# A change to a kernel

A Trainium2 kernel in Tile. Each change is traced through the code before it is run; then its result is given, and at the end why.

## The reference

~~~python
import math
import jax, jax.numpy as jnp
from jax import lax
import numpy as np
D_MODEL = 1024
BATCH = 1
SEQ = 1024
DEPTH = 2
N_MIXERS = 2
EXPAND = 2
E = EXPAND * D_MODEL
A_HEADS = 4
A_DH = E // A_HEADS
A_CONV = 4
QKV_BLOCK = 4
CHUNK = 64
B_CONV = 3
PLE_DIM = 256
N_A = (DEPTH + 1) // 2
N_B = DEPTH // 2
ALPHA = (2.0 * DEPTH) ** 0.25
BETA = (8.0 * DEPTH) ** -0.25
LN_EPS = 1e-5
GN_EPS = 1e-6
kernel_name = "hybrid_mlstm_shortconv_deepnorm"
def _layer_norm(x, g, b):
    xf = x.astype(jnp.float32)
    mu = jnp.mean(xf, axis=-1, keepdims=True)
    var = jnp.mean(jnp.square(xf - mu), axis=-1, keepdims=True)
    y = (xf - mu) * lax.rsqrt(var + LN_EPS) * g.astype(jnp.float32) + b.astype(jnp.float32)
    return y.astype(x.dtype)
def _causal_dwconv(u, w):
    K = w.shape[0]
    return lax.conv_general_dilated(
        u, w[:, None, :].astype(u.dtype), window_strides=(1,), padding=[(K - 1, 0)],
        dimension_numbers=("NWC", "WIO", "NWC"), feature_group_count=u.shape[-1])
def _blockdiag(u, w):
    g, blk, _ = w.shape
    ub = u.reshape(u.shape[:-1] + (g, blk))
    return jnp.einsum("bsgi,gio->bsgo", ub, w.astype(u.dtype)).reshape(u.shape)
def _mlstm_cell(q, k, v, i_pre, f_pre):
    Bsz, S, _ = q.shape
    nc = S // CHUNK
    def heads(t):
        return t.astype(jnp.float32).reshape(Bsz, nc, CHUNK, A_HEADS, A_DH).transpose(1, 0, 3, 2, 4)
    def gates(t):
        return t.astype(jnp.float32).reshape(Bsz, nc, CHUNK, A_HEADS).transpose(1, 0, 3, 2)
    qh = heads(q)
    kh = heads(k) * (A_DH ** -0.5)
    vh = heads(v)
    ig = gates(i_pre)
    lf = jax.nn.log_sigmoid(gates(f_pre))
    causal = jnp.tril(jnp.ones((CHUNK, CHUNK), dtype=bool))
    def body(carry, xs):
        C, n, m = carry
        qc, kc, vc, igc, lfc = xs
        a = jnp.cumsum(lfc, axis=-1)
        Dm = a[..., :, None] - a[..., None, :] + igc[..., None, :]
        Dm = jnp.where(causal, Dm, -jnp.inf)
        g = a + m[..., None]
        mj = jnp.maximum(g, jnp.max(Dm, axis=-1))
        sc = jnp.einsum("bhjd,bhsd->bhjs", qc, kc) * jnp.exp(Dm - mj[..., None])
        inter = jnp.exp(g - mj)
        num = jnp.einsum("bhjs,bhsd->bhjd", sc, vc) \
            + inter[..., None] * jnp.einsum("bhjk,bhvk->bhjv", qc, C)
        den = jnp.sum(sc, axis=-1) + inter * jnp.einsum("bhjk,bhk->bhj", qc, n)
        h = num / jnp.maximum(jnp.abs(den), jnp.exp(-mj))[..., None]
        aL = a[..., -1]
        ws = aL[..., None] - a + igc
        m_new = jnp.maximum(aL + m, jnp.max(ws, axis=-1))
        decay = jnp.exp(ws - m_new[..., None])
        carry_scale = jnp.exp(aL + m - m_new)
        C_new = carry_scale[..., None, None] * C + jnp.einsum("bhsv,bhsk->bhvk", vc * decay[..., None], kc)
        n_new = carry_scale[..., None] * n + jnp.einsum("bhs,bhsk->bhk", decay, kc)
        return (C_new, n_new, m_new), h
    init = (jnp.zeros((Bsz, A_HEADS, A_DH, A_DH), jnp.float32),
            jnp.zeros((Bsz, A_HEADS, A_DH), jnp.float32),
            jnp.zeros((Bsz, A_HEADS), jnp.float32))
    _, hs = lax.scan(body, init, (qh, kh, vh, ig, lf))
    return hs.transpose(1, 0, 3, 2, 4).reshape(Bsz, S, A_HEADS, A_DH)
def _mlstm_branch(x, w_in, conv_w, conv_b, w_q, w_k, w_v, b_i, b_f, gn_w, skip, w_out):
    Bsz, S, _ = x.shape
    proj = x @ w_in.astype(x.dtype)
    xm, o_pre, z, gts = jnp.split(proj, [E, 2 * E, 3 * E], axis=-1)
    i_pre = gts[..., :A_HEADS] + b_i.astype(x.dtype)
    f_pre = gts[..., A_HEADS:] + b_f.astype(x.dtype)
    xc = jax.nn.silu(_causal_dwconv(xm, conv_w) + conv_b.astype(x.dtype))
    q = _blockdiag(xc, w_q)
    k = _blockdiag(xc, w_k)
    v = _blockdiag(xm, w_v)
    h = _mlstm_cell(q, k, v, i_pre, f_pre)
    mu = jnp.mean(h, axis=-1, keepdims=True)
    var = jnp.mean(jnp.square(h - mu), axis=-1, keepdims=True)
    hn = ((h - mu) * lax.rsqrt(var + GN_EPS)).reshape(Bsz, S, E) * gn_w.astype(jnp.float32)
    y = (jax.nn.sigmoid(o_pre.astype(jnp.float32)) * hn
         + skip.astype(jnp.float32) * xc.astype(jnp.float32)) * jax.nn.silu(z.astype(jnp.float32))
    return y.astype(x.dtype) @ w_out.astype(x.dtype)
def _shortconv_branch(x, w_in, conv_w, w_out):
    proj = x @ w_in.astype(x.dtype)
    bg, cg, hx, z = jnp.split(proj, 4, axis=-1)
    u = _causal_dwconv(cg * hx, conv_w)
    y = jax.nn.silu(z) * bg * u
    return y @ w_out.astype(x.dtype)
def setup_inputs(seed: int = 0) -> dict:
    key = jax.random.key(seed)
    ks = jax.random.split(key, 24)
    nrm = jax.random.normal
    f32 = jnp.float32
    return {
        "x": nrm(ks[0], (BATCH, SEQ, D_MODEL), f32),
        "p": nrm(ks[1], (DEPTH, BATCH, SEQ, PLE_DIM), f32),
        "a_w_in": nrm(ks[2], (N_A, D_MODEL, 3 * E + 2 * A_HEADS), f32) * D_MODEL ** -0.5,
        "a_conv_w": nrm(ks[3], (N_A, A_CONV, E), f32) * A_CONV ** -0.5,
        "a_conv_b": 0.01 * nrm(ks[4], (N_A, E), f32),
        "a_w_q": nrm(ks[5], (N_A, E // QKV_BLOCK, QKV_BLOCK, QKV_BLOCK), f32) * QKV_BLOCK ** -0.5,
        "a_w_k": nrm(ks[6], (N_A, E // QKV_BLOCK, QKV_BLOCK, QKV_BLOCK), f32) * QKV_BLOCK ** -0.5,
        "a_w_v": nrm(ks[7], (N_A, E // QKV_BLOCK, QKV_BLOCK, QKV_BLOCK), f32) * QKV_BLOCK ** -0.5,
        "a_b_i": 0.1 * nrm(ks[8], (N_A, A_HEADS), f32),
        "a_b_f": jnp.linspace(3.0, 6.0, A_HEADS, dtype=f32)[None, :] + 0.1 * nrm(ks[9], (N_A, A_HEADS), f32),
        "a_gn_w": 1.0 + 0.02 * nrm(ks[10], (N_A, E), f32),
        "a_skip": 1.0 + 0.02 * nrm(ks[11], (N_A, E), f32),
        "a_w_out": nrm(ks[12], (N_A, E, D_MODEL), f32) * (E ** -0.5) * BETA,
        "b_w_in": nrm(ks[13], (N_B, D_MODEL, 4 * E), f32) * D_MODEL ** -0.5,
        "b_conv_w": nrm(ks[14], (N_B, B_CONV, E), f32) * B_CONV ** -0.5,
        "b_w_out": nrm(ks[15], (N_B, E, D_MODEL), f32) * (E ** -0.5) * BETA,
        "ln_g": 1.0 + 0.02 * nrm(ks[16], (DEPTH, D_MODEL), f32),
        "ln_b": 0.02 * nrm(ks[17], (DEPTH, D_MODEL), f32),
        "ple_w": nrm(ks[18], (DEPTH, PLE_DIM, D_MODEL), f32) * PLE_DIM ** -0.5,
        "ple_gate_w": nrm(ks[19], (DEPTH, D_MODEL, D_MODEL), f32) * D_MODEL ** -0.5,
    }
def reference(x, p, a_w_in, a_conv_w, a_conv_b, a_w_q, a_w_k, a_w_v, a_b_i, a_b_f, a_gn_w,
              a_skip, a_w_out, b_w_in, b_conv_w, b_w_out, ln_g, ln_b, ple_w, ple_gate_w):
    for i in range(DEPTH):
        j = i // N_MIXERS
        if i % N_MIXERS == 0:
            y = _mlstm_branch(x, a_w_in[j], a_conv_w[j], a_conv_b[j], a_w_q[j], a_w_k[j], a_w_v[j],
                              a_b_i[j], a_b_f[j], a_gn_w[j], a_skip[j], a_w_out[j])
        else:
            y = _shortconv_branch(x, b_w_in[j], b_conv_w[j], b_w_out[j])
        x = _layer_norm(ALPHA * x + y, ln_g[i], ln_b[i])
        gate = jax.nn.sigmoid(x @ ple_gate_w[i].astype(x.dtype))
        x = x + gate * (p[i].astype(x.dtype) @ ple_w[i].astype(x.dtype))
    return x
_drawn_inputs = setup_inputs
def setup_inputs(seed=0):
    import zlib
    import numpy as np
    out = dict(_drawn_inputs(seed))
    spreads = {}
    factors = {'a_conv_b': 8.0, 'a_b_i': 64.0, 'a_gn_w': 47.093, 'a_skip': 43.168}
    for name, (base, spread) in spreads.items():
        noise = np.random.default_rng([zlib.crc32(name.encode()), seed]).standard_normal(out[name].shape)
        drawn = base * np.exp(spread * noise) if base else spread * noise
        out[name] = __import__('jax').numpy.asarray(drawn.astype(out[name].dtype))
    for name, factor in factors.items():
        out[name] = (out[name] * factor).astype(out[name].dtype)
    return out
~~~

## The kernel

This version passes the check below. Parts that the changes do not touch are left out, as marked.

~~~python
import math
from contextlib import ExitStack
import concourse.bass as bass
import concourse.tile as tile
from concourse import mybir
from concourse._compat import with_exitstack
F32 = mybir.dt.float32
F32R = mybir.dt.float32r
AF = mybir.ActivationFunctionType
ALU = mybir.AluOpType
P = 128
HALF = 512
SEQ = 1024
DM = 1024
E = 2048
HEADS = 4
CTH = 4
ALPHA = 4.0 ** 0.25
LN_EPS = 1e-5
GN_EPS = 1e-6
FAR = 1.0e30
SLOTS = 98
WARM = 10
GATE_WAITS = (1, 2, 3)
EARLY = "XXXOXO"
PACE = 2.6
SETTLE = 3
AHEAD = {"load": 4, "split": 2}
LATE = {"load": 4, "split": 2}
@with_exitstack
def trunk(ctx: ExitStack, tc: tile.TileContext, I, out: bass.AP):
    nc = tc.nc
    cp = ctx.enter_context(tc.tile_pool(name="const", bufs=1))
    sl = ctx.enter_context(tc.tile_pool(name="slots", bufs=SLOTS))
    sm = ctx.enter_context(tc.tile_pool(name="small", bufs=4))
    ps = ctx.enter_context(tc.tile_pool(name="psum", bufs=8, space=bass.MemoryType.PSUM))
    dr = ctx.enter_context(tc.tile_pool(name="scratch", bufs=1, space=bass.MemoryType.DRAM))
    count = [0]
    part = ["a"]
    def slot(dt=F32):
        count[0] += 1
        return sl.tile([P, HALF], dt, tag="s", name=f"{part[0]}_{count[0]}")
    def bank(dt=F32):
        count[0] += 1
        return ps.tile([P, HALF], dt, tag="p", name=f"P{part[0]}_{count[0]}")
    def small(shape, tag):
        count[0] += 1
        return sm.tile(shape, F32, tag=tag, name=f"{tag}{count[0]}")
    def const(shape, name):
        return cp.tile(shape, F32, name=name)
    mm = nc.tensor.matmul
    def split(src, hi_on, lo_on):
        hi, lo = slot(F32R), slot(F32R)
        if hi_on == "act":
            nc.scalar.copy(hi, src)
        else:
            nc.vector.tensor_copy(hi, src)
        (nc.vector if lo_on == "dve" else nc.gpsimd).tensor_tensor(
            out=lo, in0=src, in1=hi.bitcast(F32), op=ALU.subtract)
        return hi, lo
    def cols(j, n=P):
        return slice(j * n, (j + 1) * n)
    def three(acc, lhs, rhs, first, last):
        (lh, ll), (rh, rl) = lhs, rhs
        mm(acc, lh, rh, start=first, stop=False)
        mm(acc, lh, rl, start=False, stop=False)
        mm(acc, ll, rh, start=False, stop=last)
    xcdram = dr.tile([16, 2, P, HALF], F32, name="xcdram")
    ydram = dr.tile([16, 2, P, HALF], F32, name="ydram")
    mdram = dr.tile([32, P], F32, name="mdram")
    x2dram = dr.tile([8, 2, P, HALF], F32, name="x2dram")
    stream = []
    WA, WB = I["wa"], I["wb"]
    for h in range(HEADS):
        nx, no = 0, 0
        for what in EARLY + "O" * (CTH - EARLY.count("O")):
            if what == "X":
                stream += [("wx", WA[CTH * h + nx, j]) for j in range(2)]
                nx += 1
            else:
                for n in (1, 2):
                    stream += [("wa", WA[16 * n + CTH * h + no, j]) for j in range(2)]
                no += 1
    for h in range(2):
        for c in range(2):
            for k in range(16):
                if c == 0:
                    stream.append(("ya", ydram[k, h]))
                stream.append(("woa", I["woa"][cols(k), cols(c, HALF)]))
    for h in range(2):
        for c in range(8):
            stream += [("wga", I["wga"][c, j]) for j in range(2)]
    for c in range(16):
        for n in (1, 2, 3, 0):
            stream += [("wb", WB[16 * n + c, j]) for j in range(2)]
    for h in range(2):
        for c in range(2):
            for k in range(16):
                stream.append(("wob", I["wob"][cols(k), cols(c, HALF)]))
    for h in range(2):
        for c in range(8):
            stream += [("wgb", I["wgb"][c, j]) for j in range(2)]
    raws, splits = {}, {}
    pos = {"raw": 0, "split": 0, "take": 0}
    ahead = {"load": 4, "split": 2}
    def fetch_one(i):
        if i not in raws:
            raws[i] = slot()
            nc.sync.dma_start(raws[i], stream[i][1])
    def split_one(i):
        fetch_one(i)
        if i not in splits:
            splits[i] = split(raws[i], "act", "dve")
            raws[i] = None
    def prepare(n):
        while pos["split"] < min(pos["take"] + n, len(stream)):
            split_one(pos["split"])
            pos["split"] += 1
    def fetch(n):
        while pos["raw"] < min(pos["take"] + n, len(stream)):
            fetch_one(pos["raw"])
            pos["raw"] += 1
    def take(kind):
        i = pos["take"]
        assert stream[i][0] == kind, (stream[i][0], kind)
        prepare(1 + ahead["split"])
        pos["take"] += 1
        fetch(ahead["load"])
        got = splits[i]
        splits[i] = None
        return got
    def take2(kind):
        return [take(kind), take(kind)]
    def step(gen, n=1):
        return all([next(gen, "end") != "end" for _ in range(n)])
    def drain(gen):
        for _ in gen:
            pass
    xsplit = [[None] * 2 for _ in range(8)]
    def load_x(k, h):
        raw = slot()
        nc.sync.dma_start(raw, I["xt"][cols(k), cols(h, HALF)])
        xsplit[k][h] = split(raw, "act", "dve")
    part[0] = "start"
    warm = cp.tile([P, HALF], mybir.dt.bfloat16, name="warm")
    nc.vector.memset(warm, 0.0)
    acc = bank()
    for n in range(WARM):
        mm(acc, warm[:, :P], warm, start=(n == 0), stop=(n == WARM - 1))
    split_one(0)
    load_x(0, 0)
    split_one(2)
    for k in (1, 2, 3):
        load_x(k, 0)
    split_one(1)
    load_x(4, 0)
    split_one(3)
    for k in (5, 6, 7):
        load_x(k, 0)
    pos["split"] = 4
    cpack = const([P, sum(n for _, n in PACK)], "cpack")
    gpack = slot()[:, :320]
    where = {}
    for key, n in PACK:
        o = sum(m for _, m in PACK[:len(where)])
        where[key] = cpack[:, o:o + n]
    ident, mask = where["ident"], where["mask"]
    convw = where["convw"].rearrange("p (a b) -> p a b", b=4)
    wv = where["wv"].rearrange("p (a b c) -> p a b c", b=4, c=4)
    bconvw = where["bconvw"].rearrange("p (a b) -> p a b", b=3)
    convb, gnw, skip = (where[k] for k in ("convb", "gnw", "skip"))
    lng, lnb = (where[k].rearrange("p (a b) -> p a b", b=8) for k in ("lng", "lnb"))
# ... lines 173 to 175 left out
    for k in range(8):
        load_x(k, 1)
        if k == 3:
            nc.sync.dma_start(cpack, I["cpack"])
            nc.sync.dma_start(gpack, I["gpack"])
    ones = const([P, P], "ones")
    nc.gpsimd.memset(ones, 1.0)
    mhalf = const([P, 4], "mhalf")
    nc.gpsimd.memset(mhalf, -0.5)
    identr = cp.tile([P, P], F32R, name="identr")
    mean = cp.tile([P, P], F32R, name="mean")
    onesr = cp.tile([P, P], F32R, name="onesr")
    qk = const([P, 4, 4, 4], "qk")
    wghl = cp.tile([P, 8, 16], F32R, name="wghl")
    def prepare_constants():
        nc.vector.tensor_copy(identr, ident)
        nc.vector.tensor_copy(onesr, ones)
        nc.vector.tensor_scalar(out=mean, in0=ones, scalar1=1.0 / DM, scalar2=None, op0=ALU.mult)
        prod = slot()[:, :256].rearrange("p (h a b c) -> p h a b c", h=4, b=4, c=4)
        for hd in range(HEADS):
            nc.vector.tensor_tensor(out=prod[:, hd], in0=wq[:, hd].unsqueeze(2).to_broadcast([P, 4, 4, 4]),
                                    in1=wk[:, hd].unsqueeze(1).to_broadcast([P, 4, 4, 4]), op=ALU.mult)
            nc.vector.tensor_reduce(out=qk[:, hd], in_=prod[:, hd], axis=mybir.AxisListType.X, op=ALU.add)
        nc.vector.tensor_scalar(out=qk, in0=qk, scalar1=512.0 ** -0.5, scalar2=None, op0=ALU.mult)
        nc.vector.tensor_copy(wghl[:, :, 0:8], wgt)
        nc.vector.tensor_tensor(out=wghl[:, :, 8:16], in0=wgt, in1=wghl[:, :, 0:8].bitcast(F32), op=ALU.subtract)
    def in_groups(ws, rhs, h, mid=None):
        accs = [bank() for _ in ws]
        for k in range(8):
            if k == 4 and mid is not None:
                mid()
            for acc, w in zip(accs, ws):
                hi, lo = w[k // 4]
                three(acc, (hi[:, cols(k % 4)], lo[:, cols(k % 4)]), rhs[k][h], k == 0, k == 7)
        return accs
    def in_group(w, rhs, h, mid=None):
        return in_groups([w], rhs, h, mid)[0]
    def transposed(parts):
        got = []
        for n in range(2):
            tp = bank(F32R)
            for j in range(4):
                nc.tensor.transpose(tp[:, cols(j)], parts[j][n], identr)
            got.append(tp.bitcast(F32))
        return got
    G = {}
    def gates():
        grow = [slot()[:16, :], slot()[:16, :]]
        for h in range(2):
            acc = bank()[:16, :]
            for k in range(8):
                for n in range(2):
                    mm(acc, wghl[:, k, :], xsplit[k][h][n], start=(k == 0 and n == 0), stop=(k == 7 and n == 1))
            nc.scalar.activation(grow[h], acc, AF.Identity, bias=where["bif"][:16, 0:1])
        yield
        gp = bank()
        for t in range(8):
            nc.tensor.transpose(gp[:, t * 16:(t + 1) * 16], grow[t // 4][:, cols(t % 4)], ident[:16, :16])
        gpv = gp[:, :128].rearrange("p (t g) -> p t g", g=16)
        gt = const([P, 8, 8], "gt")
        nc.vector.tensor_copy(gt, gpv[:, :, 0:8])
        nc.vector.tensor_tensor(out=gt, in0=gt, in1=gpv[:, :, 8:16], op=ALU.add)
        gi, gf = gt[:, :, 0:4], gt[:, :, 4:8]
        shp = [P, 8, 4]
        nabs, e1, u, lf = (const(shp, n) for n in ("nabs", "e1", "u1", "lf"))
        nc.vector.scalar_tensor_tensor(out=nabs, in0=gf, scalar=-1.0, in1=gf, op0=ALU.mult, op1=ALU.min)
        nc.scalar.activation(e1, nabs, AF.Exp)
        nc.vector.tensor_scalar(out=u, in0=e1, scalar1=1.0, scalar2=None, op0=ALU.add)
        ln = const(shp, "ln")
        nc.scalar.activation(ln, u, AF.Ln)
        du = const(shp, "du")
        nc.vector.scalar_tensor_tensor(out=du, in0=u, scalar=-1.0, in1=e1, op0=ALU.add, op1=ALU.subtract)
        nc.vector.reciprocal(u, u)
        nc.vector.tensor_tensor(out=du, in0=du, in1=u, op=ALU.mult)
        nc.vector.tensor_tensor(out=ln, in0=ln, in1=du, op=ALU.subtract)
        nc.vector.scalar_tensor_tensor(out=lf, in0=gf, scalar=0.0, in1=ln, op0=ALU.min, op1=ALU.subtract)
        yield
        ap_ = bank()
        lf2 = lf.rearrange("p t h -> p (t h)")
        mm(ap_[:, 0:32], triu, lf2, start=True, stop=True)
        mm(ap_[:, 32:64], ones, lf2, start=True, stop=True)
        at = const([P, 2, 8, 4], "at")
        nc.vector.tensor_copy(at.rearrange("p a t h -> p (a t h)"), ap_[:, :64])
        aloc, tot = at[:, 0], at[:, 1]
        b = const(shp, "bs")
        nc.vector.tensor_tensor(out=b, in0=gi, in1=aloc, op=ALU.subtract)
        yield
        bp = bank()
        nc.tensor.transpose(bp[:32, :P], b.rearrange("p t h -> p (t h)"), ident)
        br = slot()[:32, :P]
# ... lines 266 to 268 left out
        yield
        clp = bank()
        mm(clp[:, :32], cm[:, P - 1:P].to_broadcast([32, P]), ident[:32, :32], start=True, stop=True)
        cl = const([P, 8, 4], "cl")
        nc.vector.tensor_copy(cl.rearrange("p t h -> p (t h)"), clp[:, :32])
        mst = const([P, 8, 4], "mst")
        nc.vector.memset(mst[:, 0, :], 0.0)
        for h in range(HEADS):
            nc.vector.tensor_tensor_scan(out=mst[:, 1:8, h], data0=cl[:, 0:7, h], data1=tot[:, 0:7, h],
                                         initial=0.0, op0=ALU.max, op1=ALU.add)
        ws = const(shp, "ws")
        nc.vector.tensor_tensor(out=ws, in0=b, in1=tot, op=ALU.add)
        et = const([P, 8, 8, 4], "et")
        for j in range(1, 8):
            if j >= 2:
                nc.vector.tensor_tensor(out=et[:, j, 0:j - 1, :], in0=et[:, j - 1, 0:j - 1, :],
                                        in1=tot[:, j - 1:j, :].to_broadcast([P, j - 1, 4]), op=ALU.add)
            nc.vector.tensor_copy(et[:, j, j - 1, :], ws[:, j - 1, :])
        yield
# ... lines 288 to 301 left out
        nc.scalar.activation(expnm, mj, AF.Exp, scale=-1.0)
        G.update(b=b, et=et, expnm=expnm)
    def taps(dst, src, before, weights, n):
        for d in range(1, n):
            tap = weights[:, n - 1 - d:n - d]
            nc.vector.scalar_tensor_tensor(out=dst[:, d:], in0=src[:, :HALF - d], scalar=tap,
                                           in1=dst[:, d:], op0=ALU.mult, op1=ALU.add)
            if before is not None:
                nc.vector.scalar_tensor_tensor(out=dst[:, :d], in0=before[:, HALF - d:], scalar=tap,
                                               in1=dst[:, :d], op0=ALU.mult, op1=ALU.add)
    for hd in range(HEADS):
# ... lines 313 to 316 left out
        qt = [[None] * 4 for _ in range(2)]
        def mix(dst, c, src, w):
            for o in range(4):
                if c == 0:
                    dst[o] = slot()
                    nc.vector.tensor_scalar(out=dst[o], in0=src, scalar1=w[:, c, o:o + 1], scalar2=None, op0=ALU.mult)
                else:
                    nc.vector.scalar_tensor_tensor(out=dst[o], in0=src, scalar=w[:, c, o:o + 1], in1=dst[o],
                                                   op0=ALU.mult, op1=ALU.add)
# ... lines 326 to 354 left out
        def advance():
            gen = work.pop(0)
            cost = next(gen, None)
            if cost is not None:
                work.insert(min(1, len(work)), gen)
            return cost or 0.0
        def tick():
            credit[0] = min(credit[0], 0.0) + PACE
            while work and credit[0] > 0:
                credit[0] -= advance()
        def start_conv(c, h, acc):
            cv = conv(c, h, acc)
            next(cv)
            work.append(cv)
        side = gates() if hd == 0 else iter(())
        place = [0]
        def between():
            if place[0] not in GATE_WAITS:
                step(side)
            place[0] += 1
            tick()
# ... lines 376 to 391 left out
        def queries(h):
            q = []
            for o in range(4):
                q.append(split(qt[h][o], "act", "dve"))
                qt[h][o] = None
                if o % 2:
                    yield 1.2
            state[h] = q, maxima(h), slot()
        def maxima(h):
            m = slot()
            src = mdram.rearrange("(t h) p -> h t p", h=HEADS)[hd, 4 * h:4 * h + 4, :]
            nc.sync.dma_start(m.rearrange("p (t c) -> p t c", c=P), src.unsqueeze(0).to_broadcast([P, 4, P]))
            return m
# ... lines 405 to 417 left out
        def scores(h, s, q):
            lo = P * max(s - 4 * h, 0)
            acc = bank()
            for c in range(CTH):
                xh, xl = xc[c][s // 4]
                three(acc[:, lo:], (xh[:, cols(s % 4)], xl[:, cols(s % 4)]),
                      (q[c][0][:, lo:], q[c][1][:, lo:]), c == 0, c == CTH - 1)
            return acc
        def weigh(h, s, sc, d, pacc):
            lo = P * max(s - 4 * h, 0)
            nc.vector.tensor_tensor(out=d[:, lo:], in0=sc[:, lo:], in1=d[:, lo:], op=ALU.mult)
            ph, pl = slot(F32R), slot(F32R)
            nc.scalar.copy(ph[:, lo:], d[:, lo:])
            nc.vector.tensor_tensor(out=pl[:, lo:], in0=d[:, lo:], in1=ph[:, lo:].bitcast(F32), op=ALU.subtract)
            if s == 0:
                nc.gpsimd.tensor_copy(pacc, d)
            else:
                nc.gpsimd.tensor_tensor(out=pacc[:, lo:], in0=pacc[:, lo:], in1=d[:, lo:], op=ALU.add)
            return ph, pl
        hnt = [[None] * 4 for _ in range(2)]
        def close(num, j, mv):
            x = slot()
            nc.scalar.copy(x, num[j])
            num[j] = x
            st = small([P, 6], "st")
            nc.vector.bn_stats(st, x)
            nc.vector.bn_aggr(mv[:, j, :], st)
# ... lines 445 to 481 left out
        def lead():
            h, s = items[len(pend)]
            q, m, pacc = state[h]
            d = decay(h, s, m)
            sc = scores(h, s, q)
            pend.append(weigh(h, s, sc, d, pacc))
        def project_gates(c, mid):
            wo = take2("wa")
            wz = take2("wa")
            for h in range(2):
# ... lines 492 to 499 left out
                mid()
        def apply_gates(c, h, so, sz):
            ct = CTH * hd + c
            x = slot()
            nc.sync.dma_start(x, xcdram[ct, h])
            nc.vector.scalar_tensor_tensor(out=so, in0=hnt[h][c], scalar=gnw[:, ct:ct + 1], in1=so,
                                           op0=ALU.mult, op1=ALU.mult)
            nc.vector.scalar_tensor_tensor(out=so, in0=x, scalar=skip[:, ct:ct + 1], in1=so,
                                           op0=ALU.mult, op1=ALU.add)
            nc.vector.tensor_tensor(out=sz, in0=sz, in1=so, op=ALU.mult)
            nc.sync.dma_start(ydram[ct, h], sz)
# ... lines 511 to 527 left out
        for what in EARLY[nx:]:
            if what == "X":
# ... lines 530 to 536 left out
                if nx == CTH:
                    work += [finish_values(0), queries(0), queries(1)]
            else:
                part[0] = "oz"
                if no == EARLY.count("O") - 1:
                    ahead.update(load=0, split=0)
                project_gates(no, between)
                no += 1
        while work:
            advance()
        drain(side)
        part[0] = "at"
        work += [finish_values(1)]
# ... lines 550 to 552 left out
        num = None
        side = iter(())
        for i, (h, s) in enumerate(items):
            if i >= 3:
                tick()
            while i == 7 and work:
                advance()
            if len(pend) < len(items):
                lead()
            if s == 0:
                num = [bank() for _ in range(4)]
                mv = small([P, 4, 2], "mv")
            ph, pl = pend[i]
            pend[i] = None
            for j in range(max(s - 4 * h, 0), 4):
                three(num[j], (ph[:, cols(j)], pl[:, cols(j)]), v[s], s == 0, s == 4 * h + j)
            if s >= 4 * h:
                close(num, s - 4 * h, mv)
            if i >= 4:
                step(side)
            if i == 7:
                ahead.update(LATE)
                fetch(3)
            if i >= 9:
                prepare(i - 8)
            if s == 4 * h + 3:
                drain(side)
                side = norm(h, num, state[h][2], mv)
        part[0] = "oz"
        if hd == HEADS - 1:
            ahead.update(load=16, split=3)
        def settle():
            if not step(side) and held:
                apply_gates(*held.pop(0))
        for c in range(no, CTH):
            project_gates(c, settle)
        drain(side)
        for item in held:
            apply_gates(*item)
    def summed(total, x):
        if not total:
            total.append(x)
        elif len(total) == 1:
            total.append(slot())
            nc.gpsimd.tensor_tensor(out=total[1], in0=total[0], in1=x, op=ALU.add)
        else:
            nc.gpsimd.tensor_tensor(out=total[1], in0=total[1], in1=x, op=ALU.add)
    def project(h, ysp, wkind, residual, r, total):
        ysplit = [None] * 16
        for c in range(2):
            res = []
            acc = [bank() for _ in range(4)]
            for k in range(16):
                if c == 0:
                    ysplit[k] = ysp(k)
                wh, wl = take(wkind)
                if k == 8:
                    for t in range(4):
                        x = slot()
                        nc.sync.dma_start(x, residual(4 * c + t, h))
                        res.append(x)
                for t in range(4):
                    three(acc[t], (wh[:, cols(t)], wl[:, cols(t)]), ysplit[k], k == 0, k == 15)
                if c == 1:
                    ysplit[k] = None
                yield
            for t in range(4):
                nc.vector.scalar_tensor_tensor(out=res[t], in0=res[t], scalar=ALPHA, in1=acc[t],
                                               op0=ALU.mult, op1=ALU.add)
                r.append(res[t])
                summed(total, res[t])
    def summed_rows(stationary, x):
        parts = split(x, "act", "dve")
        yield
        acc = bank()
        for n in range(2):
            mm(acc, stationary, parts[n], start=(n == 0), stop=(n == 1))
        return acc
    def layer_norm(layer, h, r, total, x, xs):
        mu = yield from summed_rows(mean, total[1])
        squares = []
        for k in range(8):
            nc.vector.tensor_tensor(out=r[k], in0=r[k], in1=mu, op=ALU.subtract)
            sq = slot()
            nc.scalar.activation(sq, r[k], AF.Square)
# ... lines 638 to 640 left out
        for _ in range(3):
            yield
        var = bank()
        for j in range(4):
            mm(var[:, cols(j, 4)], squares[1][:, cols(j)], ones[:, :4], start=True, stop=True)
        rt = small([P, 4], "rt")
        nc.vector.tensor_scalar(out=rt, in0=var[:, :16].rearrange("p (j c) -> p j c", c=4)[:, :, 0],
                                scalar1=1.0 / DM, scalar2=LN_EPS, op0=ALU.mult, op1=ALU.add)
        nc.gpsimd.tensor_tensor(out=rt, in0=rt, in1=mhalf, op=ALU.pow)
        diag = slot()
# ... lines 651 to 653 left out
        for _ in range(2):
            yield
        rs = yield from summed_rows(onesr, diag)
        yield
        for k in range(8):
            nc.vector.tensor_tensor(out=r[k], in0=r[k], in1=rs, op=ALU.mult)
            nc.scalar.activation(r[k], r[k], AF.Identity, bias=lnb[:, layer, k:k + 1], scale=lng[:, layer, k:k + 1])
            x[k][h] = r[k]
            xs[k][h] = split(r[k], "act", "dve")
            r[k] = None
            yield
    def ple_operands(layer, pw, pt, deeper):
        todo = [(pw, I["plew"][layer, cols(k), cols(c, HALF)]) for k in range(2) for c in range(2)]
        todo += [(pt[0], I["pt"][layer, cols(k), cols(0, HALF)]) for k in range(2)]
        for n, (dst, src) in enumerate(todo):
            raw = slot()
            nc.sync.dma_start(raw, src)
            yield
            dst.append(split(raw, "act", "dve"))
            ahead["split"] += deeper
            ahead["load"] += deeper
    def second_pt(layer, pt):
        for k in range(2):
            raw = slot()
            nc.sync.dma_start(raw, I["pt"][layer, cols(k), cols(1, HALF)])
            yield
            pt[1].append(split(raw, "act", "dve"))
            yield
    def grid(n, m):
        return [[None] * m for _ in range(n)]
    def both_halves(layer, ysp, wkind, residual, late, early):
        x, xs = grid(8, 2), grid(8, 2)
        rs, totals = [[], []], [[], []]
        for n, _ in enumerate(project(0, ysp(0), wkind, residual, rs[0], totals[0])):
            if n == 29:
                early()
        side = layer_norm(layer, 0, rs[0], totals[0], x, xs)
        for n, _ in enumerate(project(1, ysp(1), wkind, residual, rs[1], totals[1])):
            if n % 2:
                step(side)
            if n >= 20:
                step(late)
        drain(side)
        drain(late)
        return x, xs, layer_norm(layer, 1, rs[1], totals[1], x, xs)
    def gated(layer, wkind, x, xs, pw, pt, side, emit):
        more = second_pt(layer, pt)
        for h in range(2):
            for c in range(8):
                w = take2(wkind)
                acc = in_group(w, xs, h, lambda: step(side))
                step(side)
                step(more)
                pp = bank()
                for k in range(2):
                    wh, wl = pw[2 * k + c // 4]
                    three(pp, (wh[:, cols(c % 4)], wl[:, cols(c % 4)]), pt[h][k], k == 0, k == 1)
                step(side)
                sg = slot()
                nc.scalar.activation(sg, acc, AF.Sigmoid)
                nc.vector.tensor_tensor(out=sg, in0=pp, in1=sg, op=ALU.mult)
                nc.vector.tensor_tensor(out=sg, in0=sg, in1=x[c][h], op=ALU.add)
                emit(c, h, sg)
            drain(side)
    part[0] = "outa"
    ahead.update(load=16, split=4)
    pw, pt = [], ([], [])
    x1, x1s, side = both_halves(0, lambda h: lambda k: take("ya"), "woa",
                                lambda k, h: I["xt"][cols(k), cols(h, HALF)],
                                ple_operands(0, pw, pt, 0), lambda: None)
    ahead.update(load=4, split=2)
    part[0] = "ga"
    x2s = grid(8, 2)
    def keep(c, h, x2):
        nc.sync.dma_start(x2dram[c, h], x2)
        x2s[c][h] = split(x2, "act", "dve")
    gated(0, "wga", x1, x1s, pw, pt, side, keep)
    part[0] = "b"
    yb = grid(16, 2)
    for c in range(16):
        w = take2("wb")
        cg = []
        for h in range(2):
            acc = in_group(w, x2s, h)
            g = slot()
            nc.scalar.copy(g, acc)
            cg.append(g)
        w = take2("wb")
        cv = []
        for h in range(2):
            acc = in_group(w, x2s, h)
            nc.vector.tensor_tensor(out=cg[h], in0=acc, in1=cg[h], op=ALU.mult)
            u = slot()
            nc.vector.tensor_scalar(out=u, in0=cg[h], scalar1=bconvw[:, c, 2:3], scalar2=None, op0=ALU.mult)
            taps(u, cg[h], cg[0] if h else None, bconvw[:, c, :], 3)
            cv.append(u)
        w = take2("wb")
        for h in range(2):
            acc = in_group(w, x2s, h)
            sz = slot()
            nc.scalar.activation(sz, acc, AF.Sigmoid)
            nc.vector.tensor_tensor(out=sz, in0=acc, in1=sz, op=ALU.mult)
            nc.vector.tensor_tensor(out=cv[h], in0=cv[h], in1=sz, op=ALU.mult)
        w = take2("wb")
        for h in range(2):
            acc = in_group(w, x2s, h)
            nc.vector.tensor_tensor(out=cv[h], in0=acc, in1=cv[h], op=ALU.mult)
            yb[c][h] = cv[h]
    part[0] = "outb"
    ybs = []
    def split_yb(n):
        while len(ybs) < min(n, 32):
            h, k = divmod(len(ybs), 16)
            ybs.append(split(yb[k][h], "act", "dve"))
            yb[k][h] = None
    def take_yb(h):
        def get(k):
            i = 16 * h + k
            split_yb(i + 1 if k == 15 else i + 2)
            got = ybs[i]
            ybs[i] = None
            return got
        return get
    ahead.update(load=6, split=3)
    pw, pt = [], ([], [])
    x3, x3s, side = both_halves(1, take_yb, "wob", lambda k, h: x2dram[k, h],
                                ple_operands(1, pw, pt, 1), lambda: split_yb(18))
    part[0] = "gb"
    gated(1, "wgb", x3, x3s, pw, pt, side,
          lambda c, h, x: nc.sync.dma_start(out[cols(c), cols(h, HALF)], x))
PACK = [("ident", 128), ("mask", 128), ("convw", 64), ("convb", 16), ("gnw", 16), ("skip", 16),
        ("wv", 64), ("bconvw", 48), ("lng", 16), ("lnb", 16), ("bif", 1)]
def _layout(inputs):
    import numpy as np
    a = {k: np.asarray(v) for k, v in inputs.items()}
    c = np.ascontiguousarray
    def stationary(w):
        k, n = w.shape
        t = w.reshape(2, 4, P, n // P, P)
        return c(t.transpose(3, 0, 2, 1, 4).reshape(n // P, 2, P, HALF))
    def per_channel(v):
        return c(v.reshape(v.shape[0] // P, P).T)
    win = a["a_w_in"][0]
    f = np.float32
    idx = np.arange(P)
    def flat(v):
        return v.reshape(P, -1)
    def channels_first(v, n):
        return flat(v.reshape(n, 16, P).transpose(2, 1, 0))
    def mixes(v):
        return flat(v.reshape(HEADS, P, 4, 4).transpose(1, 0, 2, 3))
    order = np.arange(E).reshape(HEADS, P, CTH).transpose(0, 2, 1).reshape(-1)
    bif = np.zeros((P, 1), f)
    bif[0:4, 0] = a["a_b_i"][0]
    bif[4:8, 0] = a["a_b_f"][0]
    small = {
        "ident": np.eye(P, dtype=f),
        "mask": np.where(idx[:, None] <= idx[None, :], f(0), f(FAR)).astype(f),
        "convw": channels_first(a["a_conv_w"][0][:, order], 4),
        "convb": per_channel(a["a_conv_b"][0][order]),
        "gnw": per_channel(a["a_gn_w"][0][order]),
        "skip": per_channel(a["a_skip"][0][order]),
        "wv": mixes(a["a_w_v"][0]),
        "bconvw": channels_first(a["b_conv_w"][0], 3),
        "lng": per_channel(a["ln_g"].reshape(-1)),
        "lnb": per_channel(a["ln_b"].reshape(-1)),
        "bif": bif,
    }
    triu = (idx[:, None] <= idx[None, :]).astype(f)
    wgt = flat(win[:, 3 * E:].reshape(8, P, 8).transpose(1, 0, 2))
    return {
        "xt": c(a["x"][0].T),
        "pt": c(a["p"][:, 0].transpose(0, 2, 1)),
        "wa": stationary(win[:, :3 * E].reshape(DM, 3, E)[:, :, order].reshape(DM, 3 * E)),
        "cpack": c(np.concatenate([small[k] for k, _ in PACK], axis=1)),
        "gpack": c(np.concatenate([triu, mixes(a["a_w_k"][0]), mixes(a["a_w_q"][0]), wgt], axis=1)),
        "woa": c(a["a_w_out"][0][order]),
        "wga": stationary(a["ple_gate_w"][0]),
        "wb": stationary(a["b_w_in"][0]),
        "wob": c(a["b_w_out"][0]),
        "wgb": stationary(a["ple_gate_w"][1]),
        "plew": c(a["ple_w"]),
    }
def build(arrays):
    import concourse.bacc as bacc
    nc = bacc.Bacc("TRN2", target_bir_lowering=False, num_devices=1)
    I = {k: nc.dram_tensor(k, v.shape, mybir.dt.from_np(v.dtype), kind="ExternalInput").ap()
         for k, v in arrays.items()}
    out = nc.dram_tensor("out", (DM, SEQ), F32, kind="ExternalOutput").ap()
    with tile.TileContext(nc) as tc:
        trunk(tc, I, out)
    return nc
def kernel(**inputs):
    from concourse.bass_utils import run_bass_kernel_spmd
    arrays = _layout(inputs)
    nc = build(arrays)
    r = run_bass_kernel_spmd(nc, [arrays], core_ids=[0])
    return r.results[0]["out"].T.reshape(1, SEQ, DM)
~~~

## The check

Each version is built for the chip and then run in the instruction-level simulator with its race detector on. The run must end, and the outputs must be finite and agree with the reference within bounds. A version can fail by a data race, a semaphore race, a deadlock, NaN or inf, wrong values, a read of memory that it has not written, or a refusal by the build. The simulator fills memory that was never written with NaN and refuses most reads of bytes that still belong to an earlier tile. Tile gives a tile its slot at its first write; tiles of one tag take their slots in the order in which the code first writes them, while other ready work may be reordered; a deadlock over slots is found when the kernel is built.

## Change 1, to the kernel above

~~~diff
--- before.py
+++ after.py
@@ -27,6 +27,7 @@
 SETTLE = 3
 AHEAD = {"load": 4, "split": 2}
 LATE = {"load": 4, "split": 2}
+ORDER = (0, 4, 1, 5, 2, 6, 3, 7)
 @with_exitstack
 def trunk(ctx: ExitStack, tc: tile.TileContext, I, out: bass.AP):
     nc = tc.nc
@@ -67,6 +68,7 @@
         mm(acc, ll, rh, start=False, stop=last)
     xcdram = dr.tile([16, 2, P, HALF], F32, name="xcdram")
     ydram = dr.tile([16, 2, P, HALF], F32, name="ydram")
+    ybdram = dr.tile([16, 2, P, HALF], F32, name="ybdram")
     mdram = dr.tile([32, P], F32, name="mdram")
     x2dram = dr.tile([8, 2, P, HALF], F32, name="x2dram")
     stream = []
@@ -88,17 +90,16 @@
                     stream.append(("ya", ydram[k, h]))
                 stream.append(("woa", I["woa"][cols(k), cols(c, HALF)]))
     for h in range(2):
-        for c in range(8):
+        for c in (range(8) if h == 0 else ORDER):
             stream += [("wga", I["wga"][c, j]) for j in range(2)]
-    for c in range(16):
-        for n in (1, 2, 3, 0):
-            stream += [("wb", WB[16 * n + c, j]) for j in range(2)]
     for h in range(2):
         for c in range(2):
             for k in range(16):
+                if c == 0:
+                    stream.append(("yb", ybdram[k, h]))
                 stream.append(("wob", I["wob"][cols(k), cols(c, HALF)]))
     for h in range(2):
-        for c in range(8):
+        for c in (range(8) if h == 0 else ORDER):
             stream += [("wgb", I["wgb"][c, j]) for j in range(2)]
     raws, splits = {}, {}
     pos = {"raw": 0, "split": 0, "take": 0}
@@ -699,7 +700,7 @@
     def gated(layer, wkind, x, xs, pw, pt, side, emit):
         more = second_pt(layer, pt)
         for h in range(2):
-            for c in range(8):
+            for c in (range(8) if h == 0 else ORDER):
                 w = take2(wkind)
                 acc = in_group(w, xs, h, lambda: step(side))
                 step(side)
@@ -723,61 +724,174 @@
                                 ple_operands(0, pw, pt, 0), lambda: None)
     ahead.update(load=4, split=2)
     part[0] = "ga"
-    x2s = grid(8, 2)
+    ops = {key: [None] * 4 for key in ("n11", "b21", "t2", "t1", "n3", "n22", "n4")}
+    raw2 = grid(8, 2)
+    def split_negative(src):
+        hi, lo = slot(F32R), slot(F32R)
+        nc.scalar.activation(hi, src, AF.Copy, scale=-1.0)
+        nc.vector.scalar_tensor_tensor(out=lo, in0=src, scalar=-1.0, in1=hi.bitcast(F32),
+                                       op0=ALU.mult, op1=ALU.subtract)
+        return hi, lo
+    def difference(a, b):
+        d = slot()
+        nc.vector.tensor_tensor(out=d, in0=a, in1=b, op=ALU.subtract)
+        return d
     def keep(c, h, x2):
         nc.sync.dma_start(x2dram[c, h], x2)
-        x2s[c][h] = split(x2, "act", "dve")
+        k = c % 4
+        raw2[c][h] = x2
+        if h == 0:
+            if c < 4:
+                ops["n11"][k] = split_negative(x2)
+            else:
+                ops["b21"][k] = split(x2, "act", "dve")
+        elif c < 4:
+            t1 = difference(x2, raw2[k][0])
+            ops["t1"][k] = split(t1, "act", "dve")
+        else:
+            n3 = difference(raw2[k][1], x2)
+            t2 = difference(raw2[k][0], n3)
+            ops["t2"][k] = split(t2, "act", "dve")
+            n4 = difference(raw2[k + 4][0], t2)
+            ops["n3"][k] = split(n3, "act", "dve")
+            ops["n4"][k] = split(n4, "act", "dve")
+            ops["n22"][k] = split_negative(x2)
+            for c, h in ((k, 0), (k, 1), (k + 4, 0), (k + 4, 1)):
+                raw2[c][h] = None
     gated(0, "wga", x1, x1s, pw, pt, side, keep)
     part[0] = "b"
-    yb = grid(16, 2)
+    PRODUCTS = ("a11", "a12", "s2", "s1", "s3", "s4", "a22")
+    MOVING = {"a11": "n11", "a12": "b21", "s2": "t2", "s1": "t1", "s3": "n3", "s4": "n22", "a22": "n4"}
+    groups = []
     for c in range(16):
-        w = take2("wb")
-        cg = []
-        for h in range(2):
-            acc = in_group(w, x2s, h)
-            g = slot()
-            nc.scalar.copy(g, acc)
-            cg.append(g)
-        w = take2("wb")
-        cv = []
-        for h in range(2):
-            acc = in_group(w, x2s, h)
-            nc.vector.tensor_tensor(out=cg[h], in0=acc, in1=cg[h], op=ALU.mult)
-            u = slot()
-            nc.vector.tensor_scalar(out=u, in0=cg[h], scalar1=bconvw[:, c, 2:3], scalar2=None, op0=ALU.mult)
-            taps(u, cg[h], cg[0] if h else None, bconvw[:, c, :], 3)
-            cv.append(u)
-        w = take2("wb")
-        for h in range(2):
-            acc = in_group(w, x2s, h)
-            sz = slot()
-            nc.scalar.activation(sz, acc, AF.Sigmoid)
-            nc.vector.tensor_tensor(out=sz, in0=acc, in1=sz, op=ALU.mult)
-            nc.vector.tensor_tensor(out=cv[h], in0=cv[h], in1=sz, op=ALU.mult)
-        w = take2("wb")
-        for h in range(2):
-            acc = in_group(w, x2s, h)
-            nc.vector.tensor_tensor(out=cv[h], in0=acc, in1=cv[h], op=ALU.mult)
-            yb[c][h] = cv[h]
+        groups += [(16 + c, 32 + c), (48 + c, c)]
+    raw_w, left = {}, {}
+    def fetch_raw(g):
+        if g < len(groups) and g not in raw_w:
+            raw_w[g] = {}
+            for i, j in ((0, 0), (0, 1), (1, 0), (1, 1)):
+                t = slot()
+                nc.sync.dma_start(t, WB[groups[g][i], j])
+                raw_w[g][f"a{i + 1}{j + 1}"] = t
+    def total(a, b):
+        d = slot()
+        nc.vector.tensor_tensor(out=d, in0=a, in1=b, op=ALU.add)
+        return d
+    def prepare_left(g, n):
+        if g >= len(groups):
+            return
+        if n == 0:
+            fetch_raw(g)
+            fetch_raw(g + 1)
+        w, what = raw_w[g], PRODUCTS[n]
+        if what == "s2":
+            w["s1"] = total(w["a21"], w["a22"])
+            w["s2"] = total(w["s1"], w["a11"])
+        elif what == "s1":
+            w["s3"] = total(w["a11"], w["a21"])
+            w["s4"] = total(w["s2"], w["a12"])
+            w["a11"] = w["a21"] = w["a12"] = w["s2"] = None
+        left[g, n] = split(w[what], "act", "dve")
+        if what not in ("a11", "a12", "s2"):
+            w[what] = None
+    order = []
+    for g in range(0, 2):
+        order += [(g, 0), (g, 1)]
+    for g in range(0, 2):
+        order += [(g, n) for n in range(2, 7)]
+    for g in range(2, len(groups)):
+        order += [(g, n) for n in range(7)]
+    LEAD = 3
+    prepared = [0]
+    def prepare_products(n):
+        while prepared[0] < min(n, len(order)):
+            prepare_left(*order[prepared[0]])
+            prepared[0] += 1
+    class Group:
+        pass
+    live = {}
+    convolved = {}
+    def evacuated(src, scale=1.0):
+        t = slot()
+        nc.scalar.activation(t, src, AF.Copy, scale=scale)
+        return t
+    def emit_y(c, h, y):
+        nc.sync.dma_start(ybdram[c, h], y)
+    def silu(z):
+        sg = slot()
+        nc.scalar.activation(sg, z, AF.Sigmoid)
+        nc.vector.tensor_tensor(out=sg, in0=z, in1=sg, op=ALU.mult)
+        return sg
+    def gate_product(a, b):
+        nc.vector.tensor_tensor(out=a, in0=a, in1=b, op=ALU.mult)
+    def convolve(c, h, src, before):
+        u = slot()
+        nc.vector.tensor_scalar(out=u, in0=src, scalar1=bconvw[:, c, 2:3], scalar2=None, op0=ALU.mult)
+        taps(u, src, before, bconvw[:, c, :], 3)
+        return u
+    def product(g, n):
+        what = PRODUCTS[n]
+        if n == 0:
+            live[g] = Group()
+        s = live[g]
+        c, gates_of = divmod(g, 2)
+        if n in (0, 1, 3):
+            acc = bank()
+            setattr(s, ("b1", "b3", None, "b2")[n], acc)
+        else:
+            acc = s.b1 if what in ("s2", "s3", "a22") else s.b2
+        wh, wl = left.pop((g, n))
+        xs = ops[MOVING[what]]
+        for k in range(4):
+            three(acc, (wh[:, cols(k)], wl[:, cols(k)]), xs[k], n in (0, 1, 3) and k == 0, k == 3)
+        if what == "a11":
+            s.m1 = evacuated(acc, -1.0)
+        elif what == "a12":
+            s.c11 = s.m1
+            nc.vector.tensor_tensor(out=s.c11, in0=acc, in1=s.m1, op=ALU.add)
+            if gates_of:
+                s.c11 = silu(s.c11)
+                if g > 1:
+                    gate_product(s.c11, convolved[c][0])
+        elif what == "s2":
+            s.u2 = evacuated(acc)
+        elif what == "s1":
+            s.m5 = evacuated(acc)
+        elif what == "s3":
+            s.c22 = s.m5
+            nc.vector.tensor_tensor(out=s.c22, in0=acc, in1=s.m5, op=ALU.add)
+        elif what == "s4":
+            s.c12 = s.u2
+            nc.vector.scalar_tensor_tensor(out=s.c12, in0=acc, scalar=-1.0, in1=s.u2,
+                                           op0=ALU.mult, op1=ALU.subtract)
+            if gates_of:
+                y = silu(s.c12)
+                gate_product(y, s.c22)
+                gate_product(y, convolved[c][1])
+                emit_y(c, 1, y)
+            else:
+                gate_product(s.c22, s.c12)
+        else:
+            if gates_of:
+                if g == 1:
+                    gate_product(s.c11, convolved[c][0])
+                nc.vector.tensor_tensor(out=s.c11, in0=acc, in1=s.c11, op=ALU.mult)
+                emit_y(c, 0, s.c11)
+                del convolved[c]
+            else:
+                nc.vector.tensor_tensor(out=s.c11, in0=acc, in1=s.c11, op=ALU.mult)
+                convolved[c] = [convolve(c, 0, s.c11, None), convolve(c, 1, s.c22, s.c11)]
+            del live[g]
+    for i, (g, n) in enumerate(order):
+        prepare_products(i + 1 + LEAD)
+        product(g, n)
     part[0] = "outb"
-    ybs = []
-    def split_yb(n):
-        while len(ybs) < min(n, 32):
-            h, k = divmod(len(ybs), 16)
-            ybs.append(split(yb[k][h], "act", "dve"))
-            yb[k][h] = None
-    def take_yb(h):
-        def get(k):
-            i = 16 * h + k
-            split_yb(i + 1 if k == 15 else i + 2)
-            got = ybs[i]
-            ybs[i] = None
-            return got
-        return get
-    ahead.update(load=6, split=3)
+    ops.clear()
+    ahead.update(load=16, split=4)
     pw, pt = [], ([], [])
-    x3, x3s, side = both_halves(1, take_yb, "wob", lambda k, h: x2dram[k, h],
-                                ple_operands(1, pw, pt, 1), lambda: split_yb(18))
+    x3, x3s, side = both_halves(1, lambda h: lambda k: take("yb"), "wob", lambda k, h: x2dram[k, h],
+                                ple_operands(1, pw, pt, 0), lambda: None)
+    ahead.update(load=4, split=2)
     part[0] = "gb"
     gated(1, "wgb", x3, x3s, pw, pt, side,
           lambda c, h, x: nc.sync.dma_start(out[cols(c), cols(h, HALF)], x))
~~~

### Trace

1. Hunks in order.
 - `ORDER` is a new tuple.
 - `ybdram`, [16, 2, P, HALF], is a new DRAM tile.
 - The stream loses its "wb" entries, gains "yb" entries before "wob", and follows `ORDER` for h=1 of "wga" and "wgb".
 - `gated` uses `ORDER` for h=1.
 - `keep` builds seven moving operand sets from x2 (tag "s") in place of `x2s`.
 - Part b becomes a seven-product block multiply with its own loader `fetch_raw`. It uses banks b1, b3, b2 (tag "p") and stores y to `ybdram`.
 - Part outb takes y from the stream through `take("yb")`.

2. Operand algebra in `keep`. n11=-b11, b21, t1=b12-b11, n3=b12-b22, t2=b11-b12+b22, n4=b21-t2, n22=-b22. Left sums: s1=a21+a22, s2=s1+a11, s3=a11+a21, s4=s2+a12. The first moving block is c<4 and the second c>=4, which matches `WB[..., j]` with j=0 and j=1. `ORDER` runs c=k before c=k+4, so `raw2[k][1]` exists when n3 is formed.

3. Do the products give C?
 - m1 = -(a11·n11) = a11·b11, and c11 = a12·b21 + m1 is right.
 - b1 after s2 holds -a11·b11 + s2·t2, saved as u2.
 - b1 after s3 holds a21·b11 + a22·(b11-b12+b22). Adding m5 = s1·t1 gives a21·b12 + a22·b22 = c22.
 - b2 after s4 holds m5 - s4·b22. Then c12 = -b2 - u2: the a21 and a22 terms cancel, leaving a11·b12 + a12·b22.
 - b1 after a22·n4 gives a21·b11 + a22·b21 = c21.
 All four blocks are correct.

4. Gate roles. Even g pairs rows (16+c, 32+c), which are cg and hx. c22·c12 is the h=1 product and c21·c11 the h=0 product, then `convolve(c, 1, s.c22, s.c11)` receives the right predecessor. Odd g pairs z with bg. For g=1, product 1 comes before g=0's product 6, so `convolved[0]` is absent there. The guard `if g > 1` defers that multiply to `if g == 1:` in product 6, where it exists.

5. PSUM. b1 opens with start at n=0,k=0. Products s2, s3 and a22 run with start=False after the ScalarE or VectorE reads. The Trainium skill's PSUM page says last_mm has no effect, and that a synchronised read in the middle of a group is allowed, with bits staying set, so the sums continue. No other tile's start can clear them, since each bank tile occupies a whole bank. Two groups at once need at most 3+3 banks of the 8. VectorE instructions here take at most one PSUM input each: `acc` with an SBUF operand. GpSimd gets none.

6. Slot tag in ga. At c=7 of h=0: x1s h0 16, x1 left 1, x1 h1 8, x1s h1 16, pw 8, pt 8, stream about 10, kept operands 21, about 88 of 98. At c=7 of h=1: 16+1+4+4+48+3+10 = 86. Part b at i=1: operands 56, raw weights 12, left pairs 8, sums 2, stream leftovers about 6, m1, about 85. None of these points exceeds 98, though the room is modest. The exact worst instant depends on omitted `layer_norm` lines.

7. Left factors. `prepare_left(g, 0)` fetches g and g+1. `s2` uses a21, a22 and a11 while all are held, and `s1` forms s3 and s4 before a11, a21, a12 and s2 are dropped. The a22 entry remains until n=6. No lookup misses.

8. Who writes each stream entry before it is fetched? Number the 32 "wga" entries 0..31. Entry 32 is now ("yb", ybdram[0, 0]), 33 is wob, 34 is ("yb", ybdram[1, 0]) and 35 is wob. Formerly entry 32 was "wb", an external input, so running ahead was harmless.

9. Run `take` through ga with `ahead.update(load=4, split=2)`.
 - At i=0, `prepare(3)` and `fetch(4)` stay inside wga.
 - At i=28 (h=1, c=3), pos["take"] becomes 29 and `fetch(4)` runs while pos["raw"] < 33. So `fetch_one(32)` issues `nc.sync.dma_start(raws[32], ybdram[0, 0])`.
 - At i=30, `prepare(3)` runs to 33, and `split_one(32)` splits that slot.
 - At i=31, `fetch(4)` reaches entry 35, so `ybdram[1, 0]` is also loaded.

10. Is anything written to `ybdram` before this? The only writer is `emit_y`, `nc.sync.dma_start(ybdram[c, h], y)`. It is called from `product`, which runs only after `gated(0, ...)` has returned. ybdram[0, 0] is written at g=1, n=6. The reads in step 9 stand earlier in the code, so dependency tracking orders the write behind the read, not the reverse. Scheduling cannot turn this round.

11. Could the entry be fetched again later? `fetch_one` tests `if i not in raws` and `split_one` tests `if i not in splits`. Both keys exist, so outb's first `take("yb")` returns the split made from the unwritten bytes. No reset of `pos` or lowering of `ahead` stands before ga's end.

12. Does the old "ya" run-ahead share this? With load=16 on the last head it reaches ya k=0..7. Those are channels of heads 0 and 1, stored by `apply_gates` long before. The comparison shows why that one is sound; "yb" has no such earlier store.

13. Remaining places. `take_yb` and `split_yb` are gone together with their users. With load=16 in outb, later yb entries are fetched after every `emit_y` in code order. `wgb` order matches `gated` for both halves. Only yb entries 32 and 34 are early.

14. Weighing. The algebra, PSUM use and gate roles hold. The certain fault on every schedule is the fetch of `ybdram[0, 0]` and `ybdram[1, 0]` during ga, before any write to that DRAM tile. The forecast is a read of never-written memory. If it were let through, the NaN fill would go through the split into the output, but the read itself is met first.

Verdict before the run: it reads memory that it has not written, or goes out of bounds (chance of passing: 3 in 100).

### Result

The version produced NaN or inf.

~~~text
NonfiniteError: ybdram_71 has 65536 nan elements, 100%
~~~

## Trying a fix

Steps 9 and 10 found it: `ybdram_71` is the unwritten tile, and 65536 is 128 × 512, one [P, HALF] block such as `ybdram[0, 0]`. The repair must stop `fetch` and `prepare` at the first "yb" entry until part b has emitted every store.

~~~diff
--- before.py
+++ after.py
@@ -103,5 +103,5 @@
             stream += [("wgb", I["wgb"][c, j]) for j in range(2)]
     raws, splits = {}, {}
-    pos = {"raw": 0, "split": 0, "take": 0}
+    pos = {"raw": 0, "split": 0, "take": 0, "end": [kind for kind, _ in stream].index("yb")}
     ahead = {"load": 4, "split": 2}
     def fetch_one(i):
@@ -115,9 +115,9 @@
             raws[i] = None
     def prepare(n):
-        while pos["split"] < min(pos["take"] + n, len(stream)):
+        while pos["split"] < min(pos["take"] + n, pos["end"]):
             split_one(pos["split"])
             pos["split"] += 1
     def fetch(n):
-        while pos["raw"] < min(pos["take"] + n, len(stream)):
+        while pos["raw"] < min(pos["take"] + n, pos["end"]):
             fetch_one(pos["raw"])
             pos["raw"] += 1
@@ -888,4 +888,5 @@
     part[0] = "outb"
     ops.clear()
+    pos["end"] = len(stream)
     ahead.update(load=16, split=4)
     pw, pt = [], ([], [])
~~~

The 32 "wga" takes all lie below the bound, and the first "yb" read now follows all 32 stores in code order, its own store among them, so Tile orders it behind that store. Part b holds six stream slots fewer: two raw tiles and two split pairs. The first outb take fetches 16 entries at once, after the seven operand sets have had their last use. The remaining risk is a fault in the seven-product part that the NaN hid, such as reopened PSUM sums or the value bounds. Chance of passing: 83 in 100.

The patched version stopped with an error in the simulator.

~~~text
RuntimeError: I-10469: start=False matmul into Pb_2195_10384 outside an open accumulation group in that PSUM bank (none started, already stopped, or the data belongs to another group): missing start=True?
~~~

### A second try, on top of the first

The first try cured the unwritten read: the run now enters part b, where a fault it hid shows. The name `Pb_…` is a `bank()` tile of part "b". In `product`, `three` gets last as `k == 3`, so product `a11` (n=0) stops the group in b1. Product `s2` (n=2) then writes b1 with start False, since start needs `n in (0, 1, 3)`; `s3`, `a22` and, in b2, `s4` repeat it. Change 1 set this off with that `three` line, and step 5 excused it by the hardware's handling of last_mm. Here every group is to open with start and close with stop. Moving the stop alone would leave the evacuations reading open groups, so each product gets its own group and VectorE carries the partial sums in SBUF.

~~~diff
--- before.py
+++ after.py
@@ -844,9 +844,9 @@
         xs = ops[MOVING[what]]
         for k in range(4):
-            three(acc, (wh[:, cols(k)], wl[:, cols(k)]), xs[k], n in (0, 1, 3) and k == 0, k == 3)
+            three(acc, (wh[:, cols(k)], wl[:, cols(k)]), xs[k], k == 0, k == 3)
         if what == "a11":
             s.m1 = evacuated(acc, -1.0)
         elif what == "a12":
-            s.c11 = s.m1
+            s.c11 = slot()
             nc.vector.tensor_tensor(out=s.c11, in0=acc, in1=s.m1, op=ALU.add)
             if gates_of:
@@ -855,10 +855,13 @@
                     gate_product(s.c11, convolved[c][0])
         elif what == "s2":
-            s.u2 = evacuated(acc)
+            s.u2 = s.m1
+            nc.vector.tensor_tensor(out=s.u2, in0=acc, in1=s.m1, op=ALU.subtract)
         elif what == "s1":
             s.m5 = evacuated(acc)
         elif what == "s3":
             s.c22 = s.m5
-            nc.vector.tensor_tensor(out=s.c22, in0=acc, in1=s.m5, op=ALU.add)
+            s.u3 = total(acc, s.u2)
+            nc.vector.tensor_tensor(out=s.u2, in0=s.u2, in1=s.m5, op=ALU.add)
+            nc.vector.tensor_tensor(out=s.c22, in0=s.u3, in1=s.m5, op=ALU.add)
         elif what == "s4":
             s.c12 = s.u2
@@ -873,4 +876,5 @@
                 gate_product(s.c22, s.c12)
         else:
+            acc = total(acc, s.u3)
             if gates_of:
                 if g == 1:
~~~

Each product is now a closed group, read after its stop. u2 is `s2` minus m1, u3 is `s3` plus u2, c22 is u3 plus m5, c12 is minus `s4` minus (u2 plus m5), and c21 is `a22` plus u3: step 3's results. Each VectorE instruction still has at most one PSUM input. The price is a few more slots, against about 85 of 98 in step 6. The remaining risks are slot room and the value bounds after seven-product cancellation. Chance of passing: 86 in 100.

The patched version passed the check.

The run confirms both repairs together; the second was not tested apart from the first, nor was the patched version run on a chip. The bound cures the early read: each "yb" load now follows its store. It puts every "yb" load behind all 32 stores in the code, though the data of an entry depends only on its own store. It also holds back the external "wob" entries 33 and 35, which could be loaded early. The running sums in PSUM are given up as well. The forecast "fetches 16 entries at once" is wrong: `prepare(5)` and `fetch(16)` load entries 32 to 48, which is 17.

## Why change 1 failed

A read placed in the code before a tile's first write gets no ordering behind that write, so here the load met the simulator's NaN fill. In the original kernel external "wb" inputs stood behind "wga", so running ahead was harmless.

The second rule is the simulator's, shown by its message: once a group is stopped, a matmul with start False, issued as `three` issues it here, may not add to it. The printed `three` calls of the original kernel opened and stopped each accumulation once, which kept them within it.

On a chip the first fault would do harm, though this was not run: `raws` and `splits` keep the early copy, so `take("yb")` would use whatever the DRAM block held before y was stored. The second would not by itself, since the Trainium skill's PSUM page gives last_mm no observable effect.

The trace in hindsight. The first fault was found, in steps 8 to 11, but its form was not quite as forecast: a refused read of unwritten memory was predicted, and the checker reported the same bytes as nonfinite in `ybdram`. Step 14's "the read itself is met first" fits the message, which names the DRAM source and no output.

Step 9 is false in one place: "At i=31, `fetch(4)` reaches entry 35, so `ybdram[1, 0]` is also loaded". Entry 34 is loaded one take earlier, at i=30, when `pos["take"]` is 31 and the bound is 35; i=31 adds only entry 35.

Step 5 missed the second fault. What it says of last_mm holds for the hardware, but it did not ask whether the simulator lets a stopped group be added to. Step 14's "PSUM use" therefore does not hold in the check.

The slot doubt of step 6, which rested partly on the omitted `layer_norm` lines, is settled by the failing version itself: it got past the build, where a slot deadlock is found. The patched version would not settle it, because its bound leaves six fewer stream slots held in part b and its sums use other slots.

To carry over. When a prefetch stream mixes external inputs with scratch DRAM the kernel writes itself, and a change moves, adds or removes entries or alters the depth, recount how far `load` and `split` run ahead and check that each scratch block's store stands before its first fetch in the code. When products add onto a used bank, check also where its group was stopped.
